# A change to a kernel

A Trainium2 kernel in Tile for eight cores. Each change is traced through the code before it is run; then its result is given, and at the end why.

## The inputs

From the reference program:

~~~python
D_MODEL = 1024
BATCH = 1
SEQ = 256
DEPTH = 1
CHUNK = 64
N_META = 16
POOL_WIDTH = 512
POOL_WINDOWS = (2, 4, 8, 16)
POOL_GROUPS = len(POOL_WINDOWS)
POOL_GROUP_DIM = POOL_WIDTH // POOL_GROUPS
POOL_OUT_DIM = D_MODEL // POOL_GROUPS
CONV_WIDTH = 512
CONV_KERNEL = 31
N_BRANCHES = 2
IN_COLS = POOL_WIDTH + 2 * CONV_WIDTH + N_BRANCHES * D_MODEL
N_EXPERTS = 32
TOP_K = 4
D_EXPERT = D_MODEL
SWIGLU_LIMIT = 7.0
SWIGLU_ALPHA = 1.702
MOE_BLOCK = 256
RMS_EPS = 1e-5
LN_EPS = 1e-5
kernel_name = "hybrid_pool_conformerconv_moe_block"
_drawn_inputs = setup_float32
def setup_float32(seed: int = 0) -> dict:
    key = jax.random.key(0)
    ks = jax.random.split(key, 24)
    f32 = jnp.float32
    n = lambda k, s, sc: jax.random.normal(k, s, f32) * sc
    L_ = DEPTH
    return {
        "x": n(ks[0], (BATCH, SEQ, D_MODEL), 1.0),
        "meta_tokens": n(ks[1], (N_META, D_MODEL), 1.0),
        "norm_mix_g": 1.0 + n(ks[2], (L_, D_MODEL), 0.05),
        "w_in": n(ks[3], (L_, D_MODEL, IN_COLS), D_MODEL ** -0.5),
        "b_in": n(ks[4], (L_, IN_COLS), 0.02),
        "w_pool_grp": n(ks[5], (L_, POOL_GROUPS, POOL_GROUP_DIM, POOL_OUT_DIM), POOL_GROUP_DIM ** -0.5),
        "pool_scale": 1.0 + n(ks[6], (L_, D_MODEL), 0.1),
        "w_dwconv": n(ks[7], (L_, CONV_KERNEL, CONV_WIDTH), CONV_KERNEL ** -0.5),
        "b_dwconv": n(ks[8], (L_, CONV_WIDTH), 0.02),
        "conv_ln_g": 1.0 + n(ks[9], (L_, CONV_WIDTH), 0.05),
        "conv_ln_b": n(ks[10], (L_, CONV_WIDTH), 0.02),
        "w_pw2": n(ks[11], (L_, CONV_WIDTH, D_MODEL), CONV_WIDTH ** -0.5),
        "b_pw2": n(ks[12], (L_, D_MODEL), 0.02),
        "w_out": n(ks[13], (L_, D_MODEL, D_MODEL), D_MODEL ** -0.5),
        "norm_ffn_g": 1.0 + n(ks[14], (L_, D_MODEL), 0.05),
        "router_w": n(ks[15], (L_, D_MODEL, N_EXPERTS), D_MODEL ** -0.5),
        "router_b": n(ks[16], (L_, N_EXPERTS), 0.01),
        "w_gate_up": n(ks[17], (L_, N_EXPERTS, D_MODEL, 2 * D_EXPERT), D_MODEL ** -0.5),
        "b_gate_up": n(ks[18], (L_, N_EXPERTS, 2 * D_EXPERT), 0.02),
        "w_down": n(ks[19], (L_, N_EXPERTS, D_EXPERT, D_MODEL), D_EXPERT ** -0.5),
        "b_down": n(ks[20], (L_, N_EXPERTS, D_MODEL), 0.02),
        "norm_final_g": 1.0 + n(ks[21], (D_MODEL,), 0.05),
    }
def setup_float32(seed=0):
    import zlib
    import numpy as np
    out = dict(_drawn_inputs(seed))
    spreads = {}
    factors = {'b_gate_up': 5.768, 'b_down': 6.568}
    for name, (base, spread) in spreads.items():
        noise = np.random.default_rng([zlib.crc32(name.encode()), seed]).standard_normal(out[name].shape)
        drawn = base * np.exp(spread * noise) if base else spread * noise
        out[name] = __import__('jax').numpy.asarray(drawn.astype(out[name].dtype))
    for name, factor in factors.items():
        out[name] = (out[name] * factor).astype(out[name].dtype)
    return out
def setup_inputs():
    return {k: jnp.asarray(v).astype(jnp.bfloat16) for k, v in setup_float32(0).items()}
~~~

## The kernel

This version passes the check below. Parts that the changes do not touch are left out, as marked.

~~~python
import concourse.bass as bass
from concourse import mybir
BF = mybir.dt.bfloat16
F32 = mybir.dt.float32
HF = mybir.dt.float16
ALU = mybir.AluOpType
ACT = mybir.ActivationFunctionType
AX = mybir.AxisListType
C8 = ("core_a", "core_b", "hbm")
RG = [list(range(8))]
D = 1024
NM = 16
L = 272
NE = 4
CAP = 64
EPS = 1e-5
def input_shard_spec():
    return {
        "w_pool_grp": (None, ("core_a", "core_b"), None, "hbm"),
        "pool_scale": (None, C8),
        "w_dwconv": (None, None, C8),
        "b_dwconv": (None, C8),
# ... lines 23 to 30 left out
def kernel(tc, ins, outs):
# ... lines 32 to 34 left out
    def sync_dep(later, earlier, why):
        tc.add_manual_dep(
            later.ins, earlier.ins.name,
            mybir.DependencyInfo(mybir.DependencyClass.Sync, mybir.DependencyReason.DATA),
            reason=why)
    def after(later, earlier):
        tc.add_manual_dep(
            later.ins, earlier.ins.name,
            mybir.DependencyInfo(mybir.DependencyClass.NoSync, mybir.DependencyReason.DATA),
            reason="issue order")
    import contextlib
    with contextlib.ExitStack() as st:
        cst = st.enter_context(tc.tile_pool(name="cst", bufs=1))
        wp = st.enter_context(tc.tile_pool(name="wp", bufs=2))
        wpc = st.enter_context(tc.tile_pool(name="wpc", bufs=1))
        est = contextlib.ExitStack()
        sb = est.enter_context(tc.tile_pool(name="sb", bufs=1))
        c_all = cst.tile([128, 8, 128], HF, name="c_all")
        recv1 = cst.tile([128, 2048], HF, name="recv1")
        hn_all = cst.tile([128, 8, 256], HF, name="hn_all")
        g_all = cst.tile([128, 2, 32], F32, name="g_all")
        recv2 = cst.tile([128, 2048], HF, name="recv2")
        o_all = cst.tile([128, 8, 256], BF, name="o_all")
        ones = cst.tile([128, 128], BF, name="ones")
        nc.vector.memset(ones[:], 1.0)
        ident = cst.tile([128, 128], BF, name="ident")
        nc.gpsimd.affine_select(ident[:], ones[:], pattern=[[-1, 128]], base=0, channel_multiplier=1,
                                compare_op=ALU.is_equal, fill=0.0)
        identh = cst.tile([128, 128], HF, name="identh")
        nc.vector.tensor_copy(identh[:], ident[:])
        tri = cst.tile([128, 128], BF, name="tri")
        nc.gpsimd.affine_select(tri[:], ones[:], pattern=[[1, 128]], base=0, channel_multiplier=-1,
                                compare_op=ALU.is_gt, fill=0.0)
        iota1 = cst.tile([128, CAP], F32, name="iota1")
        nc.gpsimd.iota(iota1[:], pattern=[[1, CAP]], base=1, channel_multiplier=0,
                       allow_small_or_imprecise_dtypes=True)
        nhalf = cst.tile([128, 4], F32, name="nhalf")
        nc.vector.memset(nhalf[:], -0.5)
        eps1 = cst.tile([128, 1], F32, name="eps1")
        nc.vector.memset(eps1[:], EPS)
        warm = cst.tile([128, 4], F32, name="warm")
        nc.scalar.activation(warm[:], nhalf[:], ACT.Sigmoid)
        xt = [sb.tile([128, D], BF, name=f"x{i}") for i in range(2)]
        xm = sb.tile([NM, D], BF, name="xm")
        w_in = sb.tile([128, 8, 512], BF, name="w_in")
        wi = ins["w_in"][0].rearrange("(k p) n -> p k n", p=128)
        rows = sb.tile([64, 128], BF, name="rows")
        b5 = sb.tile([1, 512], BF, name="b5")
# ... lines 83 to 104 left out
        bdw = sb.tile([1, 64], BF, name="bdw")
        nc.gpsimd.dma_start(out=bdw[:], in_=ins["b_dwconv"][:, :])
        w_pool = sb.tile([128, 128], BF, name="w_pool")
        nc.gpsimd.dma_start(out=w_pool[:], in_=ins["w_pool_grp"][0, 0])
        wgu = ins["w_gate_up"]
        wdn = ins["w_down"]
        gu_t, dn_t = [], []
        prev = []
        def load_gu(e, pool):
            g_l = []
            for k in range(8):
                t_ = pool.tile([128, 2048], BF, name=f"gu{k}", tag=f"gu{k}")
                g_l.append(t_)
                i_ = nc.sync.dma_start(out=t_[:], in_=wgu[0, e, k * 128:(k + 1) * 128, :])
                if len(prev) >= 3:
                    sync_dep(i_, prev[-3], "pace")
                prev.append(i_)
            gu_t.append(g_l)
        def load_dn(e, pool):
            d_l = []
            for k in range(4):
                t_ = pool.tile([128, 2048], BF, name=f"dn{k}", tag=f"dn{k}")
# ... lines 127 to 142 left out
        sel = cst.tile([128, 2, 32], HF, name="sel")
# ... lines 144 to 148 left out
        identf = cst.tile([128, 128], F32, name="identf")
        nc.vector.tensor_copy(identf[:], ident[:])
        m4 = cst.tile([128, 128], F32, name="m4")
        id32 = cst.tile([128, 32], F32, name="id32")
# ... lines 153 to 155 left out
        ident2 = cst.tile([128, 64], BF, name="ident2")
        nc.vector.tensor_tensor(ident2[:], ident[:, 0:64], ident[:, 64:128], op=ALU.add)
        ptab = cst.tile([128, 8, 4], F32, name="ptab")
        nc.vector.memset(ptab[:], 0.0)
        for g, w in enumerate((2, 4, 8, 16)):
            nc.vector.memset(ptab[:, 2 * g:2 * g + 2, g:g + 1], 1.0 / w)
        pcoef = cst.tile([128, 4], F32, name="pcoef")
        nc.vector.tensor_copy(pcoef[:], ptab[:, bass.ds(pid, 1), :].rearrange("p a g -> p (a g)"))
        with tc.collective(replica_groups=RG, shared_outs=[c_all[:], recv1[:], hn_all[:], g_all[:], recv2[:], o_all[:]],
                           sems=7) as cc:
            s_c, s_r1, s_hn, s_g, s_f, s_f3, s_o = cc.sems
            with tc.psum_pool(name="psA", bufs=8) as pp:
                def bank(dt=F32):
                    n = 512 if dt == F32 else 1024
                    return pp.tile([128, n], dt, name="bank", tag="bank")
                pr_ps = bank(BF)
                nc.tensor.transpose(pr_ps[:, 0:64], rows[:], ident[0:64, 0:64])
                cols = cst.tile([128, 64], F32, name="cols")
                nc.vector.tensor_copy(cols[:], pr_ps[:, 0:64])
                g_mix = lambda k: cols[:, k:k + 1]
                g_ffn = lambda k: cols[:, 8 + k:9 + k]
                onel = sb.tile([1, L], BF, name="onel")
                nc.vector.memset(onel[:], 1.0)
                ss = sb.tile([128, 3], F32, name="ss")
                nc.vector.memset(ss[:], 1.0)
                junk = sb.tile([128, D], BF, name="junk", tag="tA0")
                junk2 = sb.tile([128, D], BF, name="junk2", tag="tA1")
                nc.scalar.activation(junk[:], xt[0][:], ACT.Square, accum_out=ss[:, 0:1])
                nc.vector.scalar_tensor_tensor(out=junk2[:], in0=xt[1][:], scalar=1.0, in1=xt[1][:], op0=ALU.mult,
                                               op1=ALU.mult, accum_out=ss[:, 1:2])
                junk3 = sb.tile([NM, D], BF, name="junk3", tag="tC")
                nc.scalar.activation(junk3[:], xm[:], ACT.Square, accum_out=ss[0:NM, 2:3])
                rs = sb.tile([128, 3], F32, name="rs")
                nc.vector.tensor_scalar(rs[:], ss[:], 1.0 / D, EPS, op0=ALU.mult, op1=ALU.add)
                pow_i = nc.gpsimd.tensor_tensor(rs[:], rs[:], nhalf[:, 0:3], op=ALU.pow)
                wdiag = sb.tile([128, 16, 64], BF, name="wdiag")
                wd_i = nc.gpsimd.tensor_tensor(
                    wdiag[:], ident2[:].unsqueeze(1).to_broadcast([128, 16, 64]),
                    cols[:, 32:48].unsqueeze(2).to_broadcast([128, 16, 64]), op=ALU.mult)
                after(wd_i, pow_i)
                def pool_dma(**kw):
                    after(nc.gpsimd.dma_start(**kw), wd_i)
                w_pw2 = sb.tile([128, 4, 128], BF, name="w_pw2")
                pool_dma(out=w_pw2[:], in_=ins["w_pw2"][0].rearrange("(p k) n -> p k n", k=4))
                lnp = sb.tile([128, 8], BF, name="lnp")
                pool_dma(out=lnp[:, 0:4], in_=ins["conv_ln_g"][0].rearrange("(p k) -> p k", k=4))
                pool_dma(out=lnp[:, 4:8], in_=ins["conv_ln_b"][0].rearrange("(p k) -> p k", k=4))
                lnf = sb.tile([128, 8], F32, name="lnf")
                nc.gpsimd.tensor_copy(lnf[:], lnp[:])
                w_out = sb.tile([128, D], BF, name="w_out")
                pool_dma(out=w_out[:], in_=ins["w_out"][0])
                xown = sb.tile([32, D], BF, name="xown")
                xv = ins["x"][0].rearrange("(t q) d -> t q d", t=2)
                pool_dma(out=xown[:], in_=xv[:, bass.ds(pid * 16, 16), :])
                rw = sb.tile([128, 8, 32], BF, name="rw")
                pool_dma(out=rw[:], in_=ins["router_w"][0].rearrange("(p k) n -> p k n", k=8))
                gfr = sb.tile([128, 8], BF, name="gfr")
                pool_dma(out=gfr[:], in_=ins["norm_ffn_g"][0].rearrange("(p k) -> p k", k=8))
                rb = sb.tile([1, 32], BF, name="rb")
                pool_dma(out=rb[:], in_=ins["router_b"][:, :])
                bgu = cst.tile([8, NE, 2, 128], BF, name="bgu")
                pool_dma(out=bgu[:], in_=ins["b_gate_up"][0].rearrange("e (g m p) -> m e g p", g=2, p=128))
                bdn = cst.tile([NE, D], BF, name="bdn")
                pool_dma(out=bdn[:], in_=ins["b_down"][0])
                gfin = sb.tile([4, 256], BF, name="gfin")
                pool_dma(out=gfin[:], in_=ins["norm_final_g"].rearrange("(q f) -> q f", q=4))
                onesw = cst.tile([8, 8, 64], BF, name="onesw")
                nc.vector.memset(onesw[:], 1.0)
                e8 = cst.tile([8, 8, 64], BF, name="e8")
                nc_e8 = nc.gpsimd.affine_select(e8[:], onesw[:], pattern=[[-1, 8], [0, 64]], base=0, channel_multiplier=1,
                                        compare_op=ALU.is_equal, fill=0.0)
                q4 = cst.tile([4, 4, 32], BF, name="q4")
                nc_q4 = nc.gpsimd.affine_select(q4[:], onesw[0:4, 0:4, 0:32], pattern=[[-1, 4], [0, 32]], base=0,
                                        channel_multiplier=1, compare_op=ALU.is_equal, fill=0.0)
                after(nc_e8, wd_i)
                after(nc_q4, wd_i)
                xs = [sb.tile([128, D], HF, name=f"xs{i}", tag=f"tA{i}") for i in range(2)]
                xsm = sb.tile([NM, D], HF, name="xsm", tag="tC")
                nc.vector.tensor_scalar(xs[0][:], xt[0][:], rs[:, 0:1], None, op0=ALU.mult)
                nc.vector.tensor_scalar(xsm[:], xm[:], rs[0:NM, 2:3], None, op0=ALU.mult)
                nc.vector.tensor_scalar(xs[1][:], xt[1][:], rs[:, 1:2], None, op0=ALU.mult)
                xT = sb.tile([128, 8, L], HF, name="xT", tag="tD")
                for k in range(8):
                    tp = bank(HF)
                    ks = slice(k * 128, (k + 1) * 128)
                    nc.tensor.transpose(tp[:, 0:NM], xsm[:, ks], identh[0:NM, 0:NM])
                    nc.tensor.transpose(tp[:, NM:NM + 128], xs[0][:, ks], identh[:])
                    nc.tensor.transpose(tp[:, NM + 128:L], xs[1][:, ks], identh[:])
                    if k % 2:
                        nc.scalar.activation(xT[:, k, :], tp[:, 0:L], ACT.Copy, scale=g_mix(k))
                    else:
                        nc.vector.tensor_scalar(xT[:, k, :], tp[:, 0:L], g_mix(k), None, op0=ALU.mult)
                def proj(c0, t0):
                    ps = bank()
                    nc.tensor.matmul(ps[:, 0:L - t0], b5[:, c0:c0 + 128], onel[:, t0:L], start=True, stop=False)
                    for k in range(8):
                        nc.tensor.matmul(ps[:, 0:L - t0], w_in[:, k, c0:c0 + 128], xT[:, k, t0:L],
                                         start=False, stop=k == 7)
                    return ps
                ps_vg = proj(128, 0)
                a2 = sb.tile([128, 288], HF, name="a2")
                nc.vector.memset(a2[:], 0.0)
                sg = sb.tile([128, L], F32, name="sg", tag="sg")
                nc.scalar.activation(sg[0:64, :], ps_vg[64:128, 0:L], ACT.Sigmoid)
                nc.vector.tensor_tensor(a2[0:64, 14:14 + L], ps_vg[0:64, 0:L], sg[0:64, :], op=ALU.mult)
                nc.scalar.copy(a2[64:128, 13:13 + L], a2[0:64, 14:14 + L])
                ps_u = proj(0, 0)
                c_ps = bank()
                for t in range(2):
                    o_ = c_ps[:, t * 64:(t + 1) * 64]
                    nc.tensor.matmul(o_, ones[0:1, :], bdw[:], start=True, stop=False)
                    for pr in range(16):
                        k0 = 2 * pr + t * 128
                        nc.tensor.matmul(o_, a2[:, k0:k0 + 128], wdiag[:, pr, :], start=False, stop=pr == 15)
                c_sb = sb.tile([128, 128], HF, name="c_sb")
# ... lines 271 to 273 left out
                rw32 = sb.tile([128, 8, 32], F32, name="rw32")
                nc.gpsimd.tensor_copy(rw32[:], rw[:])
                ps_ga = proj(256, NM)
                ps_gb = proj(384, NM)
                sga = sb.tile([128, 256], F32, name="sga")
                sgb = sb.tile([128, 256], F32, name="sgb")
                nc.scalar.activation(sga[:], ps_ga[:, 0:256], ACT.Sigmoid)
                nc.scalar.activation(sgb[:], ps_gb[:, 0:256], ACT.Sigmoid)
                u = sb.tile([128, L], F32, name="u", tag="u")
                nc.vector.tensor_copy(u[:], ps_u[:, 0:L])
                win = [u]
                for i, w in enumerate((1, 2, 4, 8)):
                    s_ = sb.tile([128, L], F32, name=f"win{i}", tag="win", bufs=3)
                    lo = 2 * w - 1
                    nc.vector.tensor_tensor(s_[:, lo:L], win[-1][:, lo:L], win[-1][:, lo - w:L - w], op=ALU.add)
                    win.append(s_)
                dacc = u
                for g in range(4):
                    n_ = sb.tile([128, 256], HF if g == 3 else F32, name=f"dacc{g}", tag="dacc", bufs=2)
# ... lines 293 to 298 left out
                m1 = sb.tile([128, 256], F32, name="m1")
                nc.vector.scalar_tensor_tensor(out=m1[:], in0=ya_ps[:, 0:256], scalar=cols[:, 16:17], in1=sga[:],
                                               op0=ALU.mult, op1=ALU.mult)
                st6 = sb.tile([128, 2, 6], F32, name="st6")
                mv = sb.tile([128, 2, 2], F32, name="mv")
                cn = sb.tile([128, 2, 512], HF, name="cn", tag="tA0")
                lrs = sb.tile([128, 2], F32, name="lrs")
                cview = c_all[:].rearrange("p r (t c) -> p t r c", t=2)
                ccop = sb.tile([128, 2, 512], HF, name="ccop", tag="tA1")
# ... lines 308 to 316 left out
                sl = sb.tile([128, 4, 256], HF, name="sl", tag="tC")
# ... lines 318 to 324 left out
                m2 = sb.tile([128, 256], F32, name="m2", tag="sg")
                nc.vector.scalar_tensor_tensor(out=m2[:], in0=yb_ps[:, 0:256], scalar=cols[:, 17:18], in1=sgb[:],
                                               op0=ALU.add, op1=ALU.mult)
                mixed = sb.tile([128, 256], HF, name="mixed")
                nc.vector.tensor_tensor(mixed[:], m1[:], m2[:], op=ALU.add)
                part1 = sb.tile([128, 2048], HF, name="part1", tag="tD")
# ... lines 331 to 345 left out
                gfb = cst.tile([128, 256], F32, name="gfb")
# ... lines 347 to 349 left out
                rbb = sb.tile([32, 32], F32, name="rbb")
# ... lines 351 to 370 left out
                hq = cst.tile([128, 256], F32, name="hq")
                nc.vector.tensor_copy(hq[:], hq_ps[:, 0:256])
                ssq = sb.tile([128, 1], F32, name="ssq")
                hjunk = sb.tile([128, 256], BF, name="hjunk")
                nc.scalar.activation(hjunk[:], hq_ps[:, 0:256], ACT.Square, accum_out=ssq[:])
                hgT = sb.tile([128, 8, 32], F32, name="hgT", tag="u")
                nc.vector.tensor_tensor(hgT[:], hT_ps[:, 0:256].rearrange("p (k t) -> p k t", k=8),
                                        gfr[:].unsqueeze(2).to_broadcast([128, 8, 32]), op=ALU.mult)
                sm_ps = bank()
                nc.tensor.matmul(sm_ps[:, 0:1], m4[:], ssq[:], start=True, stop=True)
                hrs = sb.tile([128, 1], F32, name="hrs")
                nc.vector.tensor_scalar(hrs[:], sm_ps[:, 0:1], 1.0 / D, EPS, op0=ALU.mult, op1=ALU.add)
                nc.gpsimd.tensor_tensor(hrs[:], hrs[:], nhalf[:, 0:1], op=ALU.pow)
                hnq = sb.tile([128, 256], HF, name="hnq")
                nc.vector.tensor_scalar(hnq[:], hq[:], hrs[:], None, op0=ALU.mult)
                inc = cc.remote_dma_broadcast_einops(hn_all[:], hnq[:], remote_sem=s_hn,
                                                     repeat="R (i j) f -> S (R j) i f", sizes={"j": 16})
                cc.wait_inc(s_hn, inc, acquire=[hn_all[:]])
                lg_ps = bank()
                for k in range(8):
                    nc.tensor.matmul(lg_ps[0:32, 0:32], hgT[:, k, :], rw32[:, k, :], start=k == 0, stop=k == 7)
                lg = sb.tile([32, 32], F32, name="lg")
                nc.vector.scalar_tensor_tensor(out=lg[:], in0=lg_ps[0:32, 0:32], scalar=hrs[0:32, :], in1=rbb[:],
                                               op0=ALU.mult, op1=ALU.add)
                m8 = sb.tile([32, 8], F32, name="m8")
                nc.vector.max(out=m8[:], in_=lg[:])
                nm = sb.tile([32, 1], F32, name="nm")
                nc.vector.tensor_scalar(nm[:], m8[:, 0:1], -1.0, None, op0=ALU.mult)
                ex = sb.tile([32, 32], F32, name="ex")
                nc.scalar.activation(ex[:], lg[:], ACT.Exp, bias=nm[:])
                exm = sb.tile([32, 32], F32, name="exm")
                es = sb.tile([32, 1], F32, name="es")
                nc.vector.scalar_tensor_tensor(out=exm[:], in0=lg[:], scalar=m8[:, 3:4], in1=ex[:], op0=ALU.is_ge,
                                               op1=ALU.mult, accum_out=es[:])
                nc.vector.reciprocal(es[:], es[:])
                gt = sb.tile([32, 32], F32, name="gt")
                nc.vector.tensor_scalar(gt[:], exm[:], es[:], None, op0=ALU.mult)
                inc = cc.remote_dma_broadcast_einops(g_all[:], gt[:], remote_sem=s_g,
                                                     repeat="R (t j) e -> S (R j) t e", sizes={"j": 16})
                cc.wait_inc(s_g, inc, acquire=[g_all[:]])
            est.close()
            wp3 = st.enter_context(tc.tile_pool(name="wp3", bufs=1, reuse_waits="tile"))
            lt = st.enter_context(tc.tile_pool(name="lt", bufs=1, reuse_waits="tile"))
            load_dn(2, wp3)
            load_gu(3, wp)
            load_dn(3, wp)
            with tc.psum_pool(name="acc", bufs=1) as pacc, tc.psum_pool(name="pf", bufs=1) as pf, \
                    tc.psum_pool(name="psB", bufs=3) as pp:
                def bank(dt=F32):
                    n = 512 if dt == F32 else 1024
                    return pp.tile([128, n], dt, name="bankB", tag="bankB")
                g4 = lt.tile([128, 2, 4], F32, name="g4")
                nc.vector.tensor_copy(g4[:], g_all[:, :, bass.ds(pid * 4, 4)])
                g4b = lt.tile([128, 2, 4], BF, name="g4b")
                nc.vector.tensor_copy(g4b[:], g4[:])
                mk = lt.tile([128, 2, 4], BF, name="mk")
                nc.vector.tensor_scalar(mk[:], g4[:], 0.0, None, op0=ALU.is_gt)
                rk_ps = bank()
                nc.tensor.matmul(rk_ps[:, 0:4], tri[:], mk[:, 0, :], start=True, stop=True)
                nc.tensor.matmul(rk_ps[:, 4:8], tri[:], mk[:, 1, :], start=True, stop=False)
                nc.tensor.matmul(rk_ps[:, 4:8], ones[:], mk[:, 0, :], start=False, stop=True)
                pos = lt.tile([128, 8], F32, name="pos")
                nc.vector.scalar_tensor_tensor(out=pos[:], in0=rk_ps[:, 0:8], scalar=1.0,
                                               in1=mk[:].rearrange("p t e -> p (t e)"), op0=ALU.add, op1=ALU.mult)
                S = lt.tile([128, 8, CAP], HF, name="S")
                nc.vector.tensor_tensor(S[:], iota1[:].unsqueeze(1).to_broadcast([128, 8, CAP]),
                                        pos[:].unsqueeze(2).to_broadcast([128, 8, CAP]), op=ALU.is_equal)
                xg = lt.tile([128, 8, NE * CAP], HF, name="xg")
                for k in range(8):
                    ps = bank()
                    for t in range(2):
                        q, f = (k // 2), (k % 2) * 128
                        nc.tensor.matmul(ps[:, 0:256], hn_all[:, q * 2 + t, f:f + 128],
                                         S[:, t * 4:(t + 1) * 4, :].rearrange("p e s -> p (e s)"),
                                         start=t == 0, stop=t == 1)
                    if k % 2:
                        nc.scalar.activation(xg[:, k, :], ps[:, 0:256], ACT.Copy, scale=g_ffn(k))
                    else:
                        nc.vector.tensor_scalar(xg[:, k, :], ps[:, 0:256], g_ffn(k), None, op0=ALU.mult)
                sgT = lt.tile([128, NE, 2, 128], HF, name="sgT")
                for t in range(2):
                    Sg = lt.tile([128, NE, 2, CAP], HF, name=f"Sg{t}")
                    nc.gpsimd.tensor_tensor(Sg[:, :, 0, :], S[:, t * 4:(t + 1) * 4, :],
                                            g4b[:, t, :].unsqueeze(2).to_broadcast([128, NE, CAP]), op=ALU.mult)
                    nc.gpsimd.tensor_copy(Sg[:, :, 1, :], Sg[:, :, 0, :])
                    ps = bank(HF)
                    for e in range(NE):
                        nc.tensor.transpose(ps[:, e * 128:(e + 1) * 128], Sg[:, e].rearrange("p a s -> p (a s)"), identh[:])
                    nc.vector.tensor_copy(sgT[:, :, t, :], ps[:, 0:512].rearrange("p (e n) -> p e n", e=NE))
                g4T = lt.tile([4, 2, 128], BF, name="g4T")
                ps = bank(BF)
                for t in range(2):
                    nc.tensor.transpose(ps[0:4, t * 128:(t + 1) * 128], g4b[:, t, :], ident[:])
                nc.vector.tensor_copy(g4T[:].rearrange("p t n -> p (t n)"), ps[0:4, 0:256])
                acc = [[pacc.tile([128, 512], F32, name=f"acc{t}{h}") for h in range(2)] for t in range(2)]
                for t in range(2):
                    for h in range(2):
                        nc.tensor.matmul(acc[t][h][:], g4T[:, t, :], bdn[:].rearrange("e (q h f) -> e q h f", h=2, f=128)[:, :, h, :], start=True, stop=False,
                                         skip_group_check=True)
                def gate_up(e):
                    pg, pu = bank(), bank()
                    for gi, ps in ((0, pg), (1, pu)):
                        nc.tensor.matmul(ps[:], bgu[:, e, gi, :], e8[:].rearrange("a b c -> a (b c)"), start=True,
                                         stop=False, skip_group_check=True)
                    for k in range(8):
                        if k == 4:
                            yield
                        for gi, ps in ((0, pg), (1, pu)):
                            for m in range(8):
                                c0 = gi * 1024 + m * 128
                                nc.tensor.matmul(ps[:, m * CAP:(m + 1) * CAP], gu_t[e][k][:, c0:c0 + 128],
                                                 xg[:, k, e * CAP:(e + 1) * CAP],
                                                 start=False, stop=k == 7, skip_group_check=True)
                    ga = lt.tile([128, 512], HF, name="ga", bufs=2)
                    nc.vector.tensor_scalar(ga[:], pg[:], 7.0, None, op0=ALU.min)
                    sg_ = lt.tile([128, 512], HF, name="sgm", bufs=2)
                    sig_i = nc.scalar.activation(sg_[:], ga[:], ACT.Sigmoid, scale=1.702)
                    if e == NE - 1:
                        after(nc.scalar.activation(warm[:], ones[:, 0:4], ACT.Sqrt), sig_i)
                    up = lt.tile([128, 512], HF, name="up", bufs=2)
                    nc.vector.tensor_scalar(up[:], pu[:], 7.0, -7.0, op0=ALU.min, op1=ALU.max)
                    gs = lt.tile([128, 512], HF, name="gs", bufs=2)
                    nc.vector.tensor_tensor(gs[:], ga[:], sg_[:], op=ALU.mult)
                    av = lt.tile([128, 8, CAP], HF, name="av", bufs=2)
                    nc.vector.scalar_tensor_tensor(out=av[:].rearrange("p m s -> p (m s)"), in0=up[:], scalar=1.0,
                                                   in1=gs[:], op0=ALU.add, op1=ALU.mult)
                    yield av
                def down(e, av):
                    py = bank()
                    for k in range(8):
                        for h in range(2):
                            nc.tensor.matmul(py[h * 64:(h + 1) * 64, :], av[:, k, :],
                                             dn_t[e][k // 2][:, k % 2, :].rearrange("p (q h f) -> p q h f", h=2, f=128)[:, :, h, :],
                                             start=k == 0, stop=k == 7, tile_position=(0, h * 64), skip_group_check=True)
                    ysb = lt.tile([128, 512], HF, name="ysb", bufs=2)
                    nc.scalar.copy(ysb[:], py[:])
                    return ysb
                def combine(e, ysb):
                    for t in range(2):
                        for h in range(2):
                            nc.tensor.matmul(acc[t][h][:], sgT[h * 64:(h + 1) * 64, e, t, :],
                                             ysb[h * 64:(h + 1) * 64, :], start=False, stop=False,
                                             tile_position=(h * 64, 0), skip_group_check=True)
                def down_q(c, av):
                    py = bank()
                    for k in range(8):
                        for h in range(2):
                            nc.tensor.matmul(py[h * 64:(h + 1) * 64, 0:128], av[:, k, :],
                                             dn_t[NE - 1][c][:, k, h * 128:(h + 1) * 128], start=k == 0, stop=k == 7,
                                             tile_position=(0, h * 64), skip_group_check=True)
                    yq = lt.tile([128, 128], HF, name="yq", bufs=2)
                    if c % 2:
                        nc.vector.tensor_copy(yq[:], py[:, 0:128])
                    else:
                        nc.scalar.copy(yq[:], py[:, 0:128])
                    return yq
                def combine_q(c, yq):
                    for t in range(2):
                        for h in range(2):
                            nc.tensor.matmul(acc[t][h][:, c * 128:(c + 1) * 128], sgT[h * 64:(h + 1) * 64, NE - 1, t, :],
                                             yq[h * 64:(h + 1) * 64, :], start=False, stop=True,
                                             tile_position=(h * 64, 0), skip_group_check=True)
                f_ps = pf.tile([128, 512], F32, name="f_ps")
                part2 = lt.tile([128, 4, 2, 256], HF, name="part2")
                ssf = lt.tile([128, 1], F32, name="ssf")
                fjunk = lt.tile([128, 256], BF, name="fjunk")
                def sum_q(qs):
                    for q in qs:
                        for t in range(2):
                            nc.tensor.matmul(f_ps[q * 32:(q + 1) * 32, 0:256], sel[:, t, :],
                                             recv2[:, q * 512 + t * 256:q * 512 + (t + 1) * 256],
                                             start=False, stop=t == 1, tile_position=(0, q * 32), skip_group_check=True)
                    ps_ = slice(qs[0] * 32, (qs[-1] + 1) * 32)
                    nc.scalar.activation(fjunk[ps_, :], f_ps[ps_, 0:256], ACT.Square, accum_out=ssf[ps_, :])
                with tc.manual_schedule(engines={mybir.EngineType.PE}):
                    nc.tensor.matmul(f_ps[:, 0:256], identf[:], hq[:], start=True, stop=False, skip_group_check=True)
                    g = [gate_up(e) for e in range(NE)]
                    run = lambda e: [v for v in g[e]][-1]
                    av0 = run(0)
                    av1 = run(1)
                    y0 = down(0, av0)
                    av2 = run(2)
                    combine(0, y0)
                    y1 = down(1, av1)
                    next(g[3])
                    combine(1, y1)
                    y2 = down(2, av2)
                    av3 = next(g[3])
                    combine(2, y2)
                    yq = [None] * 4
                    for c in range(3):
                        yq[c] = down_q(c, av3)
# ... lines 563 to 565 left out
                    for t in range(2):
                        for h, cp in ((0, nc.vector.tensor_copy), (1, nc.scalar.copy)):
                            cp(part2[:, 0:3, t, h * 128:(h + 1) * 128], acc[t][h][:, 0:384].rearrange("p (q f) -> p q f", q=3))
                    inc = cc.remote_dma_broadcast_einops(
                        recv2[:, 0:1536], part2[:, 0:3].rearrange("p q t f -> p (q t f)"), remote_sem=s_f,
# ... lines 571 to 573 left out
                    for t in range(2):
                        for h, cp in ((0, nc.vector.tensor_copy), (1, nc.scalar.copy)):
                            cp(part2[:, 3, t, h * 128:(h + 1) * 128], acc[t][h][:, 384:512])
                    inc3 = cc.remote_dma_broadcast_einops(
                        recv2[:, 1536:2048], part2[:, 3].rearrange("p t f -> p (t f)"), remote_sem=s_f3,
# ... lines 579 to 582 left out
                    sum_q([3])
                    sm2 = bank()
                    nc.tensor.matmul(sm2[:, 0:1], m4[:], ssf[:], start=True, stop=True)
                std = lt.tile([128, 1], F32, name="std")
                nc.scalar.activation(std[:], sm2[:, 0:1], ACT.Sqrt, scale=1.0 / D, bias=eps1[:])
                nc.vector.reciprocal(std[:], std[:])
                oq = lt.tile([128, 256], BF, name="oq")
                nc.vector.scalar_tensor_tensor(out=oq[:], in0=f_ps[:, 0:256], scalar=std[:], in1=gfb[:], op0=ALU.mult,
                                               op1=ALU.mult)
                inc = cc.remote_dma_broadcast_einops(o_all[:], oq[:], remote_sem=s_o,
                                                     repeat="R (i j) f -> S (R j) i f", sizes={"j": 16})
# ... lines 594 to 599 left out
~~~

## The check

Each version is built for the chip and then run in the instruction-level simulator with its race detector on. The run must end, and the outputs must be finite and agree with the reference within bounds. A version can fail by a data race, a semaphore race, a deadlock, NaN or inf, wrong values, a read of memory that it has not written, or a refusal by the build. The simulator fills memory that was never written with NaN and refuses most reads of bytes that still belong to an earlier tile. Tile gives a tile its slot at its first write; tiles of one tag take their slots in the order in which the code first writes them, while other ready work may be reordered; a deadlock over slots is found when the kernel is built.

## Change 1, to the kernel above

~~~diff
--- before.py
+++ after.py
@@ -213,19 +213,20 @@
                 pool_dma(out=gfr[:], in_=ins["norm_ffn_g"][0].rearrange("(p k) -> p k", k=8))
                 rb = sb.tile([1, 32], BF, name="rb")
                 pool_dma(out=rb[:], in_=ins["router_b"][:, :])
-                bgu = cst.tile([8, NE, 2, 128], BF, name="bgu")
-                pool_dma(out=bgu[:], in_=ins["b_gate_up"][0].rearrange("e (g m p) -> m e g p", g=2, p=128))
+                bgu = cst.tile([9, NE, 2, 128], BF, name="bgu")
+                for gi in range(2):
+                    nc.vector.memset(bgu[:, :, gi, :], float(gi))
+                pool_dma(out=bgu[0:8], in_=ins["b_gate_up"][0].rearrange("e (g m p) -> m e g p", g=2, p=128))
                 bdn = cst.tile([NE, D], BF, name="bdn")
                 pool_dma(out=bdn[:], in_=ins["b_down"][0])
                 gfin = sb.tile([4, 256], BF, name="gfin")
                 pool_dma(out=gfin[:], in_=ins["norm_final_g"].rearrange("(q f) -> q f", q=4))
-                onesw = cst.tile([8, 8, 64], BF, name="onesw")
-                nc.vector.memset(onesw[:], 1.0)
-                e8 = cst.tile([8, 8, 64], BF, name="e8")
-                nc_e8 = nc.gpsimd.affine_select(e8[:], onesw[:], pattern=[[-1, 8], [0, 64]], base=0, channel_multiplier=1,
-                                        compare_op=ALU.is_equal, fill=0.0)
+                e8 = cst.tile([9, 8, 64], BF, name="e8")
+                nc.vector.memset(e8[:], 1.0)
+                nc_e8 = nc.gpsimd.affine_select(e8[0:8], e8[0:8], pattern=[[-1, 8], [0, 64]], base=0,
+                                                channel_multiplier=1, compare_op=ALU.is_equal, fill=0.0)
                 q4 = cst.tile([4, 4, 32], BF, name="q4")
-                nc_q4 = nc.gpsimd.affine_select(q4[:], onesw[0:4, 0:4, 0:32], pattern=[[-1, 4], [0, 32]], base=0,
+                nc_q4 = nc.gpsimd.affine_select(q4[:], ones[0:4, :].rearrange("a (b c) -> a b c", b=4), pattern=[[-1, 4], [0, 32]], base=0,
                                         channel_multiplier=1, compare_op=ALU.is_equal, fill=0.0)
                 after(nc_e8, wd_i)
                 after(nc_q4, wd_i)
@@ -432,31 +433,48 @@
                 pos = lt.tile([128, 8], F32, name="pos")
                 nc.vector.scalar_tensor_tensor(out=pos[:], in0=rk_ps[:, 0:8], scalar=1.0,
                                                in1=mk[:].rearrange("p t e -> p (t e)"), op0=ALU.add, op1=ALU.mult)
-                S = lt.tile([128, 8, CAP], HF, name="S")
-                nc.vector.tensor_tensor(S[:], iota1[:].unsqueeze(1).to_broadcast([128, 8, CAP]),
-                                        pos[:].unsqueeze(2).to_broadcast([128, 8, CAP]), op=ALU.is_equal)
-                xg = lt.tile([128, 8, NE * CAP], HF, name="xg")
-                for k in range(8):
-                    ps = bank()
+                def dispatch(p):
+                    pp_ = pos
+                    if p:
+                        pp_ = lt.tile([128, 8], F32, name="posp")
+                        nc.vector.tensor_scalar(pp_[:], pos[:], float(-CAP * p), None, op0=ALU.add)
+                    S = lt.tile([128, 8, CAP], HF, name="S")
+                    nc.vector.tensor_tensor(S[:], iota1[:].unsqueeze(1).to_broadcast([128, 8, CAP]),
+                                            pp_[:].unsqueeze(2).to_broadcast([128, 8, CAP]), op=ALU.is_equal)
+                    xg = lt.tile([128, 8, NE * CAP], HF, name="xg")
+                    for k in range(8):
+                        ps = bank()
+                        for t in range(2):
+                            q, f = (k // 2), (k % 2) * 128
+                            nc.tensor.matmul(ps[:, 0:256], hn_all[:, q * 2 + t, f:f + 128],
+                                             S[:, t * 4:(t + 1) * 4, :].rearrange("p e s -> p (e s)"),
+                                             start=t == 0, stop=t == 1)
+                        if k % 2:
+                            nc.scalar.activation(xg[:, k, :], ps[:, 0:256], ACT.Copy, scale=g_ffn(k))
+                        else:
+                            nc.vector.tensor_scalar(xg[:, k, :], ps[:, 0:256], g_ffn(k), None, op0=ALU.mult)
+                    sgT = lt.tile([128, NE, 2, 128], HF, name="sgTp" if p else "sgT")
                     for t in range(2):
-                        q, f = (k // 2), (k % 2) * 128
-                        nc.tensor.matmul(ps[:, 0:256], hn_all[:, q * 2 + t, f:f + 128],
-                                         S[:, t * 4:(t + 1) * 4, :].rearrange("p e s -> p (e s)"),
-                                         start=t == 0, stop=t == 1)
-                    if k % 2:
-                        nc.scalar.activation(xg[:, k, :], ps[:, 0:256], ACT.Copy, scale=g_ffn(k))
-                    else:
-                        nc.vector.tensor_scalar(xg[:, k, :], ps[:, 0:256], g_ffn(k), None, op0=ALU.mult)
-                sgT = lt.tile([128, NE, 2, 128], HF, name="sgT")
-                for t in range(2):
-                    Sg = lt.tile([128, NE, 2, CAP], HF, name=f"Sg{t}")
-                    nc.gpsimd.tensor_tensor(Sg[:, :, 0, :], S[:, t * 4:(t + 1) * 4, :],
-                                            g4b[:, t, :].unsqueeze(2).to_broadcast([128, NE, CAP]), op=ALU.mult)
-                    nc.gpsimd.tensor_copy(Sg[:, :, 1, :], Sg[:, :, 0, :])
-                    ps = bank(HF)
-                    for e in range(NE):
-                        nc.tensor.transpose(ps[:, e * 128:(e + 1) * 128], Sg[:, e].rearrange("p a s -> p (a s)"), identh[:])
-                    nc.vector.tensor_copy(sgT[:, :, t, :], ps[:, 0:512].rearrange("p (e n) -> p e n", e=NE))
+                        Sg = lt.tile([128, NE, 2, CAP], HF, name=f"Sg{t}")
+                        nc.gpsimd.tensor_tensor(Sg[:, :, 0, :], S[:, t * 4:(t + 1) * 4, :],
+                                                g4b[:, t, :].unsqueeze(2).to_broadcast([128, NE, CAP]), op=ALU.mult)
+                        nc.gpsimd.tensor_copy(Sg[:, :, 1, :], Sg[:, :, 0, :])
+                        ps = bank(HF)
+                        for e in range(NE):
+                            nc.tensor.transpose(ps[:, e * 128:(e + 1) * 128], Sg[:, e].rearrange("p a s -> p (a s)"),
+                                                identh[:])
+                        nc.vector.tensor_copy(sgT[:, :, t, :], ps[:, 0:512].rearrange("p (e n) -> p e n", e=NE))
+                    return xg, sgT
+                xg0, sgT0 = dispatch(0)
+                for t in range(2):
+                    nc.tensor.matmul(rk_ps[0:1, 8:12], ones[:, 0:1], mk[:, t, :], start=t == 0, stop=t == 1)
+                cmax = lt.tile([1, 1], F32, name="cmax")
+                nc.vector.tensor_reduce(out=cmax[:], in_=rk_ps[0:1, 8:12], axis=AX.X, op=ALU.max)
+                cnt_i = lt.tile([1, 1], mybir.dt.int32, name="cnt_i")
+                nc.vector.tensor_copy(cnt_i[:], cmax[:])
+                ET = mybir.EngineType
+                cnt = nc.values_load(cnt_i[0:1, 0:1], engines=(ET.PE, ET.Activation, ET.DVE, ET.Pool), min_val=0,
+                                     max_val=256)
                 g4T = lt.tile([4, 2, 128], BF, name="g4T")
                 ps = bank(BF)
                 for t in range(2):
@@ -467,7 +485,7 @@
                     for h in range(2):
                         nc.tensor.matmul(acc[t][h][:], g4T[:, t, :], bdn[:].rearrange("e (q h f) -> e q h f", h=2, f=128)[:, :, h, :], start=True, stop=False,
                                          skip_group_check=True)
-                def gate_up(e):
+                def gate_up(e, xg, gw, sfx=""):
                     pg, pu = bank(), bank()
                     for gi, ps in ((0, pg), (1, pu)):
                         nc.tensor.matmul(ps[:], bgu[:, e, gi, :], e8[:].rearrange("a b c -> a (b c)"), start=True,
@@ -478,34 +496,34 @@
                         for gi, ps in ((0, pg), (1, pu)):
                             for m in range(8):
                                 c0 = gi * 1024 + m * 128
-                                nc.tensor.matmul(ps[:, m * CAP:(m + 1) * CAP], gu_t[e][k][:, c0:c0 + 128],
+                                nc.tensor.matmul(ps[:, m * CAP:(m + 1) * CAP], gw[k][:, c0:c0 + 128],
                                                  xg[:, k, e * CAP:(e + 1) * CAP],
                                                  start=False, stop=k == 7, skip_group_check=True)
                     ga = lt.tile([128, 512], HF, name="ga", bufs=2)
                     nc.vector.tensor_scalar(ga[:], pg[:], 7.0, None, op0=ALU.min)
                     sg_ = lt.tile([128, 512], HF, name="sgm", bufs=2)
                     sig_i = nc.scalar.activation(sg_[:], ga[:], ACT.Sigmoid, scale=1.702)
-                    if e == NE - 1:
+                    if e == NE - 1 and not sfx:
                         after(nc.scalar.activation(warm[:], ones[:, 0:4], ACT.Sqrt), sig_i)
                     up = lt.tile([128, 512], HF, name="up", bufs=2)
-                    nc.vector.tensor_scalar(up[:], pu[:], 7.0, -7.0, op0=ALU.min, op1=ALU.max)
+                    nc.vector.tensor_scalar(up[:], pu[:], 8.0, -6.0, op0=ALU.min, op1=ALU.max)
                     gs = lt.tile([128, 512], HF, name="gs", bufs=2)
-                    nc.vector.tensor_tensor(gs[:], ga[:], sg_[:], op=ALU.mult)
-                    av = lt.tile([128, 8, CAP], HF, name="av", bufs=2)
-                    nc.vector.scalar_tensor_tensor(out=av[:].rearrange("p m s -> p (m s)"), in0=up[:], scalar=1.0,
-                                                   in1=gs[:], op0=ALU.add, op1=ALU.mult)
+                    nc.vector.tensor_tensor(gs[:], up[:], ga[:], op=ALU.mult)
+                    av = lt.tile([128, 8, CAP], HF, name="av" + sfx, bufs=1 if sfx else 2)
+                    nc.vector.tensor_tensor(av[:].rearrange("p m s -> p (m s)"), gs[:], sg_[:], op=ALU.mult)
                     yield av
-                def down(e, av):
+                def down(av, dw):
                     py = bank()
                     for k in range(8):
                         for h in range(2):
                             nc.tensor.matmul(py[h * 64:(h + 1) * 64, :], av[:, k, :],
-                                             dn_t[e][k // 2][:, k % 2, :].rearrange("p (q h f) -> p q h f", h=2, f=128)[:, :, h, :],
+                                             dw[k // 2][:, k % 2, :].rearrange("p (q h f) -> p q h f", h=2,
+                                                                                               f=128)[:, :, h, :],
                                              start=k == 0, stop=k == 7, tile_position=(0, h * 64), skip_group_check=True)
                     ysb = lt.tile([128, 512], HF, name="ysb", bufs=2)
                     nc.scalar.copy(ysb[:], py[:])
                     return ysb
-                def combine(e, ysb):
+                def combine(e, sgT, ysb):
                     for t in range(2):
                         for h in range(2):
                             nc.tensor.matmul(acc[t][h][:], sgT[h * 64:(h + 1) * 64, e, t, :],
@@ -527,9 +545,26 @@
                 def combine_q(c, yq):
                     for t in range(2):
                         for h in range(2):
-                            nc.tensor.matmul(acc[t][h][:, c * 128:(c + 1) * 128], sgT[h * 64:(h + 1) * 64, NE - 1, t, :],
+                            nc.tensor.matmul(acc[t][h][:, c * 128:(c + 1) * 128], sgT0[h * 64:(h + 1) * 64, NE - 1, t, :],
                                              yq[h * 64:(h + 1) * 64, :], start=False, stop=True,
                                              tile_position=(h * 64, 0), skip_group_check=True)
+                def overflow(p):
+                    with tc.If(cnt > CAP * p):
+                        xg, sgT = dispatch(p)
+                        for e in range(NE):
+                            gw, dw = [], []
+                            for k in range(8):
+                                gw.append(wpc.tile([128, 2048], BF, name=f"gu{k}", tag=f"gu{k}"))
+                                nc.gpsimd.dma_start(out=gw[k][:], in_=wgu[0, e, k * 128:(k + 1) * 128, :])
+                            for k in range(4):
+                                dw.append(wp3.tile([128, 2048], BF, name=f"dn{k}", tag=f"dn{k}")[:].rearrange(
+                                    "p (a n) -> p a n", a=2))
+                                nc.gpsimd.dma_start(out=dw[k], in_=wdn[0, e, k * 256:(k + 1) * 256, :].rearrange(
+                                    "(a p) n -> p a n", p=128))
+                            av = [v for v in gate_up(e, xg, gw, "o")][-1]
+                            combine(e, sgT, down(av, dw))
+                        if p < 3:
+                            overflow(p + 1)
                 f_ps = pf.tile([128, 512], F32, name="f_ps")
                 part2 = lt.tile([128, 4, 2, 256], HF, name="part2")
                 ssf = lt.tile([128, 1], F32, name="ssf")
@@ -544,19 +579,20 @@
                     nc.scalar.activation(fjunk[ps_, :], f_ps[ps_, 0:256], ACT.Square, accum_out=ssf[ps_, :])
                 with tc.manual_schedule(engines={mybir.EngineType.PE}):
                     nc.tensor.matmul(f_ps[:, 0:256], identf[:], hq[:], start=True, stop=False, skip_group_check=True)
-                    g = [gate_up(e) for e in range(NE)]
+                    g = [gate_up(e, xg0, gu_t[e]) for e in range(NE)]
                     run = lambda e: [v for v in g[e]][-1]
                     av0 = run(0)
                     av1 = run(1)
-                    y0 = down(0, av0)
+                    y0 = down(av0, dn_t[0])
                     av2 = run(2)
-                    combine(0, y0)
-                    y1 = down(1, av1)
+                    combine(0, sgT0, y0)
+                    y1 = down(av1, dn_t[1])
                     next(g[3])
-                    combine(1, y1)
-                    y2 = down(2, av2)
+                    combine(1, sgT0, y1)
+                    y2 = down(av2, dn_t[2])
                     av3 = next(g[3])
-                    combine(2, y2)
+                    combine(2, sgT0, y2)
+                    overflow(1)
                     yq = [None] * 4
                     for c in range(3):
                         yq[c] = down_q(c, av3)
~~~

### Trace

1. The diff, hunk by hunk.
 - `bgu` grows from 8 to 9 partitions and gets two memsets; its DMA now targets `bgu[0:8]`. `e8` becomes [9, 8, 64], memset and then selected in place. `onesw` is removed, and `q4` selects from a view of `ones`.
 - The dispatch code becomes `dispatch(p)`, with tags `posp`, `S`, `xg`, `sgT`/`sgTp`, `Sg0`, `Sg1`. A count goes to `rk_ps[0:1, 8:12]`, then `cmax`, `cnt_i` and a register value `cnt`.
 - `gate_up` takes `xg, gw, sfx`; the clamp is 8/-6 and the products are reordered; tag `avo` is added.
 - `down` and `combine` take their operands as arguments, and `combine_q` reads `sgT0`.
 - `overflow(p)` is added: nested `tc.If`, Pool DMAs into `wpc` tags `gu0..7` and `wp3` tags `dn0..3`.
 - The schedule passes the new arguments and calls `overflow(1)` after `combine(2, ...)`.

2. Bias row. Who writes row 8 of `bgu`? `nc.vector.memset(bgu[:, :, gi, :], float(gi))` covers all 9 partitions from partition 0: row 8 is 0.0 for gi=0 and 1.0 for gi=1. The DMA then overwrites rows 0..7, and Tile's access tracking orders the overlapping writes. The matmul has K=9: `bgu[:, e, gi, :]` is [9,128] and `e8` is [9,512]. Row 8 of `e8` stays 1.0 because the select touches only `e8[0:8]`. So `pu` holds u+1 and `pg` is unchanged.

3. Activation. Old: (clamp(u,-7,7)+1)·(ga·sig). New: clamp(u+1,-6,8)·ga·sig. Both bounds shift by exactly 1, so the value matches. Could fp16 overflow in `gs = up*ga`? |up| is at most 8 and `ga` is at most 7; a strongly negative `ga` of even some tens gives hundreds, far under the fp16 range. Both tensor inputs are SBUF tiles from partition 0.

4. `e8` in place: `affine_select(e8[0:8], e8[0:8], ...)` reads and writes the same elements, so each Q7 core stays in its own partitions. The VectorE memset precedes it through the tile dependency. `ones[0:4, :]` split with b=4 gives [4,4,32], the shape of `q4`, all 1.0 in bf16. Whether an omitted line names `onesw` cannot be seen; no printed line after the change does.

5. The count and PSUM. `rk_ps[0:1, 8:12]` gets `ones[:, 0:1]` (K=128, M=1) against `mk[:, t, :]` (N=4), start at t=0. Does that start damage columns 0..7? The Trainium skill's PSUM page states that the first matmul of a group clears the written bits of the whole bank in the quadrant, not the data. Columns 4:8 would be harmed only if the clear fell between their two matmuls. Those stand earlier in the code and write the same bank of the same tile, `rk_ps`, so the count matmuls stay behind them in queue order. `pos` reads data, which survives. Columns 8:12 are written before `tensor_reduce` reads them. A VectorE read against a TensorE write of the same bank is serialized by Tile's bank tracking.

6. Does a longer-lived `rk_ps` block its tag? `bankB` has 3 slots. `dispatch(0)` asks for eight banks for k=0..7 and two for transposes while `rk_ps` remains live. Two other slots can serve them, each freed by its evacuation. If the allocator instead wanted the `rk_ps` slot for the third request, releasing it needs only the two count matmuls and `cmax`, which depend on `mk` and `ones` and are free to be reordered, since this code is outside `manual_schedule`. No cycle forms.

7. Register. `cnt_i` is int32, copied from an exact fp32 count between 0 and 256; the declared bounds 0..256 contain it. The value is loaded on PE, Activation, DVE and Pool. Instructions inside the `If` use exactly these: matmuls, activations, vector ops, Pool ops and `nc.gpsimd.dma_start`. No SP instruction is inside, so the missing engine has nothing to branch around. The Trainium skill does not say how the builder treats the engines of such a condition.

8. Is the branch taken? Mean load is 256·4/32 = 32 tokens per expert. The earlier version drops tokens above rank 64 and passes, so counts above 64 are absent or small enough to matter little. If taken: `posp = pos - 64p`; unselected tokens become -64p and never match iota 1..64, rank 65 matches slot 1, rank 128 slot 64. Nested thresholds 64, 128, 192 cover up to 256. The selections of successive p are disjoint, so nothing is counted twice; the `b_down` term enters `acc` once, outside.

9. Slots inside the branch. For e=0, `gw` claims `wpc` tags `gu0..7` with one buffer. Which expert sits there is on omitted lines, but experts 0 to 3 have all passed through `gate_up` before `overflow(1)`, so every gate/up reader precedes it. `dn0..3` of `wp3` hold expert 2, last read by `down(av2, dn_t[2])`, also earlier. Expert 3's down weights, still needed, were loaded with `load_dn(3, wp)`, another pool. For e=1..3 each tag waits on the preceding expert's matmuls. `xg` reuses `xg0`, last read in `g[3]`; `sgT0` remains live for `combine_q` and has its own tag against `sgTp`. `av3` remains in `av`, while the branch uses `avo`.

10. Banks inside the branch, with PE order fixed: dispatch banks retire one at a time; `pg` and `pu` take two, `py` a third. Before the `If`, the banks of expert 3 are read by its vector ops and `y2` by ScalarE, all earlier in code. The next expert's `pg` waits on evacuations already ahead of it. Nested `overflow(2)` starts after the last combine. No PE instruction waits for one behind it.

11. Accumulation: combines inside use start=False on `acc`, begun by the bias matmuls, and precede `combine_q`; skipping them leaves the same accumulation as before. `ga`, `sgm`, `up`, `gs` and `ysb` are dead across the branch. The `warm` Sqrt is skipped by `not sfx`, so its dependency remains only in the main pass.

12. Space. PSUM stays 4+1+3 = 8 banks. SBUF, printed tiles in bytes per partition after the change: `cst` about 29312 (with `onesw` gone); `wp` 8·4096·2 + 4·4096·2 = 98304; `wpc` 32768; `wp3` 16384. For `lt`, the earlier tiles come to 27840; `sgTp` 2048, `avo` 1024 and three 32-byte tiles add 3168, giving 31008. Total 29312+98304+32768+16384+31008 = 207776 against about 212,800 usable, about 5,000 spare. Omitted `cst` tiles could use some, but net growth is only 2144.

13. Argument bookkeeping: `down(av0, dn_t[0])` indexes `dw[k // 2][:, k % 2, :]`; in the branch `dw` is a [128,2,1024] view, and the DMA rows `(a p)` with a=2 match chunk 2·(k//2)+k%2. `g = [gate_up(e, xg0, gu_t[e])...]` reads lists filled for four experts. `next(g[3])` still yields at k=4 and then `av`.

14. Weighing. No certain fault appears. The riskiest new access is the Pool refill of `wp3`/`wpc` slots inside a conditional within the fixed PE order; it closes on `y2 = down(av2, dn_t[2])` and `av3 = next(g[3])` standing before `overflow(1)`. Remaining doubt is a build refusal or slot deadlock around the nested `If`. The forecast is a pass.

Verdict before the run: it passes the check (chance of passing: 72 in 100).

### Result

The version passed the check.

## Why change 1 passed

A near version deadlocked:

~~~text
concourse.bass_interp.DeadlockException: Deadlock detected!
Tile av_1622 (needed by I-1401, BassTileConditionalBlock from kernel.py::552) is waiting for a slot of tag 'av' (without tag= or offset=, a tile's tag is its name) of pool 'lt' (bufs=2); only 1 of that tag's slots is held (by av_1395), but this control-flow block can't start until as many are free as its body uses.
If the tiles on a line above must be live at the same time, raise bufs= for their tag or give some of them another tag.
Core 0, ins I-3844, InstMatmult from kernel.py::536 deadlocked waiting for instruction I-3007, InstMatmult from kernel.py::519 to start in instruction I-3844
[cut]
~~~

From that version to this one:

~~~diff
--- before.py
+++ after.py
@@ -486,5 +486,5 @@
                         nc.tensor.matmul(acc[t][h][:], g4T[:, t, :], bdn[:].rearrange("e (q h f) -> e q h f", h=2, f=128)[:, :, h, :], start=True, stop=False,
                                          skip_group_check=True)
-                def gate_up(e, xg, gw):
+                def gate_up(e, xg, gw, sfx=""):
                     pg, pu = bank(), bank()
                     for gi, ps in ((0, pg), (1, pu)):
@@ -504,5 +504,5 @@
                     sg_ = lt.tile([128, 512], HF, name="sgm", bufs=2)
                     sig_i = nc.scalar.activation(sg_[:], ga[:], ACT.Sigmoid, scale=1.702)
-                    if e == NE - 1:
+                    if e == NE - 1 and not sfx:
                         after(nc.scalar.activation(warm[:], ones[:, 0:4], ACT.Sqrt), sig_i)
                     up = lt.tile([128, 512], HF, name="up", bufs=2)
@@ -510,5 +510,5 @@
                     gs = lt.tile([128, 512], HF, name="gs", bufs=2)
                     nc.vector.tensor_tensor(gs[:], up[:], ga[:], op=ALU.mult)
-                    av = lt.tile([128, 8, CAP], HF, name="av", bufs=2)
+                    av = lt.tile([128, 8, CAP], HF, name="av" + sfx, bufs=1 if sfx else 2)
                     nc.vector.tensor_tensor(av[:].rearrange("p m s -> p (m s)"), gs[:], sg_[:], op=ALU.mult)
                     yield av
@@ -562,5 +562,5 @@
                                 nc.gpsimd.dma_start(out=dw[k], in_=wdn[0, e, k * 256:(k + 1) * 256, :].rearrange(
                                     "(a p) n -> p a n", p=128))
-                            av = [v for v in gate_up(e, xg, gw)][-1]
+                            av = [v for v in gate_up(e, xg, gw, "o")][-1]
                             combine(e, sgT, down(av, dw))
                         if p < 3:
~~~

The weakest place is a tile that stays live across the `tc.If`. `av3 = next(g[3])` stands before `overflow(1)`, and its reader `yq[c] = down_q(c, av3)` stands after it, with the PE order fixed by `manual_schedule`. So `av3` cannot give up its slot until the block has run.

The deciding rule comes from the message: a control-flow block "can't start until as many are free as its body uses". In the near version the body's `gate_up(e, xg, gw)` made its result tile under tag `av`, with `bufs=2`. Four experts cycle through both slots, so the block needs two free. One is held by `av_1395`. That is `av3`, since `down` reads `av0`, `av1` and `av2` for the last time before `overflow(1)`. Block and reader then wait on each other.

The passing version writes `name="av" + sfx, bufs=1 if sfx else 2` and calls `gate_up(e, xg, gw, "o")`. Of these two tags the body uses only `avo`, of which nothing is live at entry. `sgT0`, which also stays live across the block, is likewise apart from the body's `sgTp`. The remaining tags in `lt` in which the body makes new tiles are dead by then: for example, `xg` has its last reader in `g[3]`, and `ysb` in `combine(2, sgT0, y2)`.

On a chip. No chip run of this version is shown, and a pass in the simulator leaves that open.

The trace in hindsight. The forecast was right. Step 9 decided it: "`av3` remains in `av`, while the branch uses `avo`". It named the protecting separation but not the rule that makes it necessary, and step 14 chose the `wp3`/`wpc` refill as the riskiest access instead. Recounted, step 12 agrees: 207776 bytes, about 5,000 spare, net growth 2144. Its total counts only printed tiles, and the former occupant of `wpc` in step 9 is unprinted. Step 7's engine handling and step 5's priority order were guesses. The pass settles step 14's doubts about a build refusal or slot deadlock around the nested `If`. Whether the branch was taken in the simulator is not shown.

To carry over. When a `tc.If` is placed between a tile's write and its later read, count for each tag in which the body makes new tiles whether as many slots as the body uses can be free at the block's start. Give the body its own tag where a live tile holds one.
